# A change to a kernel

A Trainium2 kernel in raw Bass. Each change is traced through the code before it is run; then its result is given, and at the end why.

## The inputs

From the reference program:

~~~python
D_MODEL = 1024
BATCH = 1
SEQ = 1024
DEPTH = 1
DEC_BATCH = 8
DEC_SEQ = 4
PAST_LEN = 4096
PAGE_SIZE = 128
D_CONV = D_MODEL // 2
CONV_WIDTH = 3
N_HEADS = 8
HEAD_DIM = 64
D_ATTN = N_HEADS * HEAD_DIM
Q_BLOCK = 128
FORGET_BIAS_INIT = 3.0
N_MEM = 256
N_XHEADS = 4
XHEAD_DIM = 128
D_XATTN = N_XHEADS * XHEAD_DIM
N_GROUPS = 4
EXPERTS_PER_GROUP = 8
N_EXPERTS = N_GROUPS * EXPERTS_PER_GROUP
TOP_K = 2
D_EXPERT = D_MODEL // 2
ROW_BLOCK = 128
D_IN = 3 * D_CONV + 3 * D_ATTN + N_HEADS + 2 * D_MODEL
RMS_EPS = 1e-6
kernel_name = 'hybrid_conv_fox_hmoe_step'
~~~

The reference program's inputs, by name, type and shape:

~~~text
x_prompt: float32 [1, 1024, 1024]
x_sample: float32 [8, 4, 1024]
cache_k: float32 [1, 320, 128, 8, 64]
cache_v: float32 [1, 320, 128, 8, 64]
cache_logf: float32 [1, 320, 128, 8]
cache_mem_k: float32 [1, 8, 256, 4, 128]
cache_mem_v: float32 [1, 8, 256, 4, 128]
state_conv: float32 [1, 8, 2, 512]
page_table: int32 [8, 32]
mem_prompt: float32 [1, 256, 1024]
norm_mix: float32 [1, 1024]
w_in: float32 [1, 1024, 5128]
b_forget: float32 [1, 8]
conv_w: float32 [1, 3, 512]
conv_b: float32 [1, 512]
w_up_conv: float32 [1, 512, 1024]
w_up_attn: float32 [1, 512, 1024]
w_mix_out: float32 [1, 1024, 1024]
norm_xattn: float32 [1, 1024]
norm_mem: float32 [1, 1024]
w_xq: float32 [1, 1024, 512]
w_xk: float32 [1, 1024, 512]
w_xv: float32 [1, 1024, 512]
w_xo: float32 [1, 512, 1024]
norm_ffn: float32 [1, 1024]
w_router_group: float32 [1, 1024, 4]
w_router_expert: float32 [1, 4, 1024, 8]
w_expert_gate: float32 [1, 32, 1024, 512]
w_expert_up: float32 [1, 32, 1024, 512]
w_expert_down: float32 [1, 32, 512, 1024]
norm_final: float32 [1024]
~~~

## The kernel

This version passes the check below. Parts that the changes do not touch are left out, as marked.

~~~python
from contextlib import ExitStack
import numpy as np
import concourse.bass as bass
from concourse import mybir
F32 = mybir.dt.float32
F32R = mybir.dt.float32r
BF16 = mybir.dt.bfloat16
I32 = mybir.dt.int32
U32 = mybir.dt.uint32
ALU = mybir.AluOpType
ACT = mybir.ActivationFunctionType
AX = mybir.AxisListType.X
ds = bass.ds
P = 128
D = 1024
KD = D // P
SEQ = 1024
DB, DS = 8, 4
NS = DB * DS
NT = SEQ + NS
PT = SEQ // P
TILES = PT + 1
DC = D // 2
KC = DC // P
H, HD = 8, 64
DA = H * HD
QH = DS * H
PAST, PAGE = 4096, 128
PAGES = PAST // PAGE
# ... lines 30 to 41 left out
NEG = -1e30
# ... lines 43 to 55 left out
C_ID, C_CAUSAL, C_BEFORE, C_PAGES, C_MASK = 0, P, 2 * P, 3 * P, 4 * P
C_DIAG = C_MASK + DB * NS
# ... lines 58 to 66 stand in the diff
    c[:, C_ID:C_ID + P] = np.eye(P)
    c[:, C_CAUSAL:C_CAUSAL + P] = np.where(r[None, :] <= r[:, None], 0.0, NEG)
# ... lines 69 to 71 left out
    hq, s = np.arange(QH), np.arange(NS)
    own = (s[None, None, :] // DS == np.arange(DB)[None, :, None]) & (s[None, None, :] % DS <= (hq % DS)[:, None, None])
    c[:QH, C_MASK:C_MASK + DB * NS] = np.where(own, 0.0, NEG).reshape(QH, -1)
    c[:, C_DIAG:C_DIAG + DA] = (r % QH // DS)[:, None] == (np.arange(DA) // HD)[None, :]
# ... lines 76 to 83 stand in the diff
class Results:
    def __init__(self, full, by_act, by_dve):
        self.full, self.by = full, {"act": by_act, "dve": by_dve}
        self.order, self.index, self.count = [], {}, {"act": 0, "dve": 0}
        self.where, self.before, self.latest, self.turn = [], [], {}, {}
    def add(self, reader, *tag, banks=tuple(range(8))):
        self.count[reader] += 1
        self.index[tag] = len(self.order)
        self.turn[banks] = self.turn.get(banks, -1) + 1
        place = banks[self.turn[banks] % len(banks)]
        self.where.append(place)
        self.before.append(self.latest.get(place))
        self.latest[place] = len(self.order)
        self.order.append((reader, self.count[reader]))
    def bank(self, *tag):
        return self.where[self.index[tag]]
    def pe_free(self, pe, *tag):
        e = self.before[self.index[tag]]
        if e is not None:
            reader, n = self.order[e]
            pe.wait_ge(self.by[reader], n)
    def made(self, eng, *tag):
        eng.wait_ge(self.full, self.index[tag] + 1)
    def read(self, eng, *tag):
        reader, n = self.order[self.index[tag]]
        eng.wait_ge(self.by[reader], n)
def build_program(nc, t):
    ctx = ExitStack()
    with ctx:
# ... lines 113 to 118 left out
        def at(name, shape, offset, dt=F32):
            return nc.alloc_sbuf_tensor_at(name, shape, dt, offset=offset).ap()
        def new(name, shape, dt=F32):
            n = 4 if dt != BF16 else 2
            for s in shape[1:]:
                n *= s
            return at(name, shape, area(n), dt)
        def sem(name):
            return ctx.enter_context(nc.semaphore(name))
        consts = new("consts", [P, CW])
        ident = consts[:, C_ID:C_ID + P]
        identb = new("identb", [P, P], BF16)
        causalb = new("causalb", [P, P], BF16)
        a_gain = area(D * 4)
# ... lines 133 to 137 left out
        pages = new("pages", [1, DB * PAGES], I32)
# ... lines 139 to 144 left out
        memKT = at("memKT", [P, XH, NMEM], a_mem)
# ... lines 146 to 151 stand in the diff
        ring = [at(f"ring{s}", [P, KD, 512], a_ring + s * KD * 512 * 4) for s in range(2)]
# ... lines 153 to 179 left out
        def bank(n):
            return ps[n // 2][:, (n % 2) * 512:(n % 2) * 512 + 512]
# ... lines 182 to 188 left out
        after = at("after", [P, 2, H, PAGE], w + 5 * 4096)
        ptot = at("ptot", [P, 2, H], w + 7 * 4096)
        pgi = at("pgi", [P, 2], w + 7 * 4096 + 64, I32)
        early = [at(f"early{s}", [P, KD, 256], a_ring + s * 8192) for s in range(2)]
        early_k = at("early_k", [P, KD, 512], a_ring + 16384)
# ... lines 194 to 231 stand in the diff
        diff4 = at("diff4", [P, HK, HT], w)
# ... lines 233 to 319 left out
        x3_d = nc.dram_tensor("x3_d", (NT, D), F32, kind="Internal").ap()
# ... lines 321 to 327 stand in the diff
        mem_in = sem("mem_in")
# ... lines 329 to 331 left out
        tail_got, abs_ready, ln_ready, lf_ready, neg_ready = (
# ... lines 333 to 340 stand in the diff
        xn_stored, qk_ready, tail_stored = (sem(n) for n in ("xn_stored", "qk_ready", "tail_stored"))
        xn_in = [sem(f"xn_in{n}") for n in range(COLS)]
        k_in = [sem(f"k_in{s}") for s in range(2)]
        v_in = [sem(f"v_in{s}") for s in range(4)]
        rev_in = [sem(f"rev_in{p}") for p in range(2)]
# ... lines 346 to 353 stand in the diff
        XA_ORDER = (PT, 4, 0, 5, 1, 6, 2, 7, 3)
# ... lines 355 to 380 left out
        R = Results(sem("result_full"), sem("read_by_act"), sem("read_by_dve"))
# ... lines 382 to 401 left out
        PROMPT0, PROMPT_SLOTS, KOUT0 = 29, 43, 30
# ... lines 403 to 409 stand in the diff
            n = (UNITS[k][1] + 1) * P
            return [(ch, c0, min(n, c0 + 512)) for ch, c0 in enumerate(range(0, n, 512))]
# ... lines 412 to 415 left out
        def halves(n):
# ... lines 417 to 428 stand in the diff
                R.add("dve", "po", NU - 1, banks=(4,))
            for k, p in halves(n):
# ... lines 431 to 434 left out
                for g, j0, nj in turn_groups(k, p):
# ... lines 436 to 460 stand in the diff
        for i in range(2):
# ... lines 462 to 600 left out
        class StepNorm:
# ... lines 602 to 623 left out
            def dve_root(self, dve, k):
                part = self.stat[:, self.parts[k][0]:self.parts[k][1]]
# ... lines 626 to 652 left out
        N_POOL = t["cache_k"].shape[0]
# ... lines 654 to 667 left out
        LOADS = {"c0": (conv_columns(0), ("sq", NSU - 1)), "c1": (conv_columns(1), ("po", NU - 1)),
# ... lines 669 to 676 left out
        def ring_load(sp, name):
            n = RING[name]
            src, after = LOADS[name]
# ... lines 680 to 695 left out
        def samples(row):
            return row[:, HALO + SEQ:UW].rearrange("p (b s) -> p b s", b=DB)
# ... lines 698 to 710 stand in the diff
        def memory_rows(h, odd):
# ... lines 712 to 717 left out
        def _(sp):
# ... lines 719 to 721 left out
            sp.dma_start(gain, t["norm_mix"].to_broadcast([P, D])).then_inc(gain_in, 16)
            load_x(6), load_x(5)
            sp.dma_start(consts, t["consts"]).then_inc(consts_in, 16)
# ... lines 725 to 729 left out
            sp.dma_start(pages, t["pages"]).then_inc(tables_in, 16)
            with nc.allow_non_contiguous_dma("page numbers, one per partition"):
                sp.dma_start(pgi, t["pages"].rearrange("a (g p) -> p (a g)", g=2)).then_inc(tables_in, 16)
            sp.dma_start(convp, t["convp"]).then_inc(tables_in, 16)
            early_load(1, O_Q)
            sp.dma_start(early_k, w3(t["w_in"], O_K)).then_inc(early_k_in, 16)
            with nc.allow_non_contiguous_dma("8 columns of w_in"):
                sp.dma_start(wfz, w3(t["w_in"], O_FZ, H)).then_inc(early_k_in, 16)
            sp.wait_ge(tables_in, 48)
            R.read(sp, "nmix", 0, 0), R.read(sp, "nmix", 0, 1)
            def load_unit(n):
                for p, page in enumerate(unit_pages(sp, n)):
# ... lines 742 to 751 stand in the diff
                for p in range(2):
# ... lines 753 to 755 left out
                    sp.dma_start(negk[hp % 2][p], neg_d[2 * hp + p:2 * hp + p + 1, 0:SEQ].to_broadcast([P, SEQ])
# ... lines 757 to 763 stand in the diff
                load_unit(n)
                if n % SU == 6 and n < (DB - 1) * SU:
                    load_rev(n // SU + 1)
# ... lines 767 to 772 stand in the diff
# ... lines 773 to 793 left out
# ... lines 794 to 800 stand in the diff
            R.read(sp, "pick")
            sp.wait_ge(gain_used, 1)
            sp.dma_start(gain, t["norm_mem"].to_broadcast([P, D])).then_inc(gain_in, 16)
# ... lines 804 to 821 left out
            sp.dma_start(gain, t["norm_xattn"].to_broadcast([P, D])).then_inc(gain_in, 16)
# ... lines 823 to 830 left out
            sp.dma_start(resid[0:NS, PT, :], t["x"][SEQ:NT, :]).then_inc(x_in[PT], 16)
# ... lines 832 to 898 left out
        def _(pe):
# ... lines 900 to 913 left out
            def turn(tag, pieces):
# ... lines 915 to 931 left out
            def do_item(kind, a, b):
# ... lines 933 to 940 left out
                else:
                    pe.wait_ge(early_in[a // 2], 16 if kind == "q" else 48)
                    early_product(kind, a, b, early_columns(a))
            for f in range(KC):
# ... lines 945 to 951 stand in the diff
# ... lines 952 to 964 left out
            def prompt_scores(k, ch):
# ... lines 966 to 968 left out
                for p in range(2):
                    rows = slice(p * HD, (p + 1) * HD)
# ... lines 971 to 1001 left out
            def new_scores():
                pe.wait_ge(qk_ready, 2)
                pe.wait_ge(side_ready, Q_READY)
                R.pe_free(pe, "snew")
                for b in range(DB):
                    for c in range(KC):
# ... lines 1008 to 1018 stand in the diff
                R.pe_free(pe, "sq", n)
                for x in range(4):
# ... lines 1021 to 1052 stand in the diff
                pe.wait_ge(side_ready, PICK_READY)
# ... lines 1054 to 1058 left out
                last.then_inc(R.full, 1)
# ... lines 1060 to 1065 stand in the diff
                    weigh_prompt(NU - 1)
                for k, p in halves(n):
# ... lines 1068 to 1070 left out
                        prompt_scores(k + 1, p)
# ... lines 1072 to 1081 stand in the diff
                if KOUT0 <= n < KOUT0 + TILES:
                    i = n - KOUT0
                    turn(("kout", i), lambda b: [(b[0:rows_of(i), c * P:(c + 1) * P], kT[:, c, i * P:i * P + rows_of(i)])
# ... lines 1085 to 1097 stand in the diff
                    last = nc.tensor.matmul(bank(R.bank(name, f, q))[:, 0:QT], weight[:, k], src[:, k, cols], start=k == 0,
                                            stop=k == HK - 1)
                last.then_inc(R.full, 1)
            def conv_blocks(name, f, q, ring_name, sums, x):
# ... lines 1102 to 1108 left out
                pe.wait_ge(wsum_ready, sums + 1)
# ... lines 1110 to 1119 left out
            pe.wait_ge(xn_in[1], 16)
# ... lines 1121 to 1129 stand in the diff
                    pick_own()
# ... lines 1131 to 1486 left out
        def _(act):
            def copy(tag, dst, src, scale=1.0, last=True):
                R.made(act, *tag)
                ins = nc.scalar.activation(dst, src(bank(R.bank(*tag))), ACT.Copy, scale=scale)
                if last:
                    ins.then_inc(R.by["act"], 1)
# ... lines 1493 to 1520 left out
            nc.scalar.activation(qs, qT[:, :, SEQ:NT], ACT.Copy).then_inc(qk_ready, 1)
# ... lines 1522 to 1524 left out
            nc.scalar.activation(ks, kT[:, :, SEQ:NT], ACT.Copy).then_inc(qk_ready, 1)
# ... lines 1526 to 1529 left out
            def exp_prompt(k, p):
                act.wait_ge(f_max, k + 1)
                n = (UNITS[k][1] + 1) * P
                nc.scalar.activation(prob[k % 2][p][:, 0:n], prob[k % 2][p][:, 0:n], ACT.Exp, bias=fneg[:, k % 2, p:p + 1],
                                     accum_out=fsum[:, k % 2, p:p + 1]).then_inc(f_exp, 1)
# ... lines 1535 to 1538 left out
            def exp_pages(b):
                act.wait_ge(s_max, b + 1)
                act.wait_ge(side_ready, SNEW_READY)
                for r in range(2):
# ... lines 1543 to 1559 stand in the diff
                    if p == 0:
# ... lines 1561 to 1566 left out
                if KOUT0 <= n < KOUT0 + TILES:
# ... lines 1568 to 1584 stand in the diff
            for x, (f, q) in enumerate(BQ):
# ... lines 1586 to 1769 left out
            for x, i in enumerate(FIN):
# ... lines 1771 to 1777 left out
                nc.scalar.activation(ss[:, 5, i:i + 1], ss[:, 4, i:i + 1], ACT.Sqrt, scale=1.0 / D, bias=epsc).then_inc(fin_root, 1)
        @block.vector
        def _(dve):
# ... lines 1781 to 1784 left out
            dve.sem_inc(made_up, 1)
# ... lines 1786 to 1801 left out
            dve.sem_inc(gain_used, 1)
            dve.wait_ge(consts_in, 16), dve.wait_ge(tables_in, 48)
# ... lines 1804 to 1806 left out
            dve.wait_ge(past_in, 32)
# ... lines 1808 to 1814 stand in the diff
                    gates = past[:, g, :].rearrange("p (s h) -> p h s", h=H)[:, h, :]
                    nc.vector.tensor_tensor_scan(after[:, g, h, 0:PAGE - 1][:, ::-1],
# ... lines 1817 to 1824 left out
            dve.sem_inc(R.by["dve"], 2)
            dve.sem_inc(after_ready, 1)
# ... lines 1827 to 1834 left out
            def spread_queries(b):
                for g in range(4):
                    rows = slice(g * 32, (g + 1) * 32)
                    nc.vector.tensor_copy(
                        qblk[b % 2].rearrange("p e (x q g) -> p e x q g", x=3, g=4)[rows, :, 0:3:2, :, g],
# ... lines 1840 to 1860 stand in the diff
                    dve.wait_ge(ln_ready, 1)
                    nc.vector.scalar_tensor_tensor(lf[:, 2, :], lf[:, 0, :], 0.0, lf[:, 1, :], ALU.min, ALU.subtract
# ... lines 1863 to 1876 left out
            def take_new():
                dve.wait_ge(nd_in, 16)
                nc.vector.tensor_tensor(nbias, consts[0:QH, C_MASK:C_MASK + DB * NS].rearrange("p (b s) -> p b s", b=DB),
# ... lines 1880 to 1895 stand in the diff
                nc.vector.tensor_copy(lfo[0:NS, PT, :], b[0:NS, PT * H:TILES * H]).then_inc(R.by["dve"], 1)
                dve.drain()
            def biased(k, ch):
                c0, c1 = chunks(k)[ch][1:]
                for p in range(2):
                    if k == 0:
                        dve.wait_ge(neg_stored, 16), dve.wait_ge(xn_stored, 16)
# ... lines 1903 to 1908 left out
                    nc.vector.tensor_tensor_reduce(out=prob[k % 2][p][:, c0:c1], in0=bank(p)[:, 0:c1 - c0],
                                                   in1=negk[k // PT % 2][p][:, c0:c1], scale=1.0, scalar=-3e38, op0=ALU.add, op1=ALU.max,
                                                   accum_out=ftop[:, k % 2, p, ch:ch + 1]).then_inc(R.by["dve"], 1)
# ... lines 1912 to 1924 left out
            def take_prompt(k):
# ... lines 1926 to 1928 left out
# ... lines 1929 to 1959 stand in the diff
                nc.vector.tensor_tensor(masked, bank(6), consts[:, C_DIAG:C_DIAG + DA], ALU.mult).then_inc(R.by["dve"], 1)
# ... lines 1961 to 2010 stand in the diff
                nc.vector.tensor_tensor(diff3[:, :, c], xnT[:, HK:KD, f], xnT[:, 0:HK, f], ALU.subtract)
# ... lines 2012 to 2017 left out
                nc.vector.tensor_tensor(diff4[:, :, c], xnT[:, HK:KD, n], sum2[:, :, c], ALU.subtract).then_inc(diffs_ready, 1)
            def conv_sums(ring_name, f, n):
# ... lines 2020 to 2030 left out
                nc.vector.tensor_tensor(rest, right, less, ALU.subtract).then_inc(wsum_ready, 1)
# ... lines 2032 to 2066 left out
            for x, (f, q) in enumerate(CQ):
# ... lines 2068 to 2076 left out
                                                   second[:, QT - NS:QT].rearrange("p (b s) -> p b s", b=DB), ALU.mult)
# ... lines 2078 to 2100 stand in the diff
                        last = nc.vector.tensor_copy(samples(uT[:, c, :])[:, :, 0:HALO], bank(R.bank("halo"))[
# ... lines 2102 to 2106 left out
                if x == 4:
                    R.made(dve, "pick")
                    for half in range(2):
                        rows = slice(half * HD, (half + 1) * HD)
# ... lines 2111 to 2554 left out
            for x, i in enumerate(FIN_PE):
                for k in range(2):
                    nc.vector.tensor_scalar(shares[x][k], ident, wgt[:, k, i:i + 1], None, ALU.mult).then_inc(fin_diag, 1)
# ... lines 2558 to 2582 left out
        def _(pool):
# ... lines 2584 to 2588 left out
            pool.wait_ge(tables_in, 48)
# ... lines 2590 to 2599 stand in the diff
                elif n >= VS:
                    pool.wait_ge(kt_ready, NSU - 1 + n - MORE_VS)
# ... lines 2602 to 2614 stand in the diff
            for n in range(VS, NSU):
# ... lines 2616 to 2751 left out
~~~

## The check

Each version is built for the chip and then run in the instruction-level simulator with its race detector on. The run must end, and the outputs must be finite and agree with the reference within bounds. A version can fail by a data race, a semaphore race, a deadlock, NaN or inf, wrong values, a read of memory that it has not written, or a refusal by the build. The simulator fills memory that was never written with NaN and refuses most reads of bytes that still belong to an earlier tile.

## Change 1, to the kernel above

~~~diff
--- before.py
+++ after.py
@@ -58,9 +58,7 @@
 C_SAME = C_DIAG + DA
 C_IOTA = C_SAME + QH
 C_TOK = C_IOTA + BLK
-C_SPREAD = C_TOK + TILES
-C_ONLY = C_SPREAD + P
-CW = C_ONLY + 1
+CW = C_TOK + TILES
 def constants():
     c = np.zeros((P, CW), np.float32)
     r = np.arange(P)
@@ -76,8 +74,6 @@
     c[:, C_SAME:C_SAME + QH] = (r % QH)[:, None] == np.arange(QH)[None, :]
     c[:, C_IOTA:C_IOTA + BLK] = np.arange(BLK)
     c[:, C_TOK:C_TOK + TILES] = r[:, None] + P * np.arange(TILES)[None, :]
-    c[:QH, C_SPREAD:C_SPREAD + P] = 4 * hq[:, None] == r[None, :]
-    c[:, C_ONLY] = np.where(r % 4 == 0, 0.0, NEG)
     return c
 def rev_selectors():
     return np.zeros((1, 1), np.float32)
@@ -146,6 +142,7 @@
         memV = at("memV", [P, 2, XH * XD], a_mem + XH * NMEM * 4)
         qs = new("qs", [P, KC, NS])
         ks = new("ks", [P, KC, NS])
+        sraw1 = new("sraw1", [P, PAGE])
         a_norm = area(KD * NT * 4)
         xnT = at("xnT", [P, KD, NT], a_norm)
         a_ring = area(2 * KD * 512 * 4)
@@ -194,38 +191,37 @@
         SU = PAGES // 4
         LAG = SU + 2
         NBLK = DA // 32
-        kt = [at(f"kt{s}", [P, NBLK, PAGE], a_ring + 16384 + s * 8192) for s in range(2)]
+        kt = [at(f"kt{s}", [P, 4, NBLK, 32], a_ring + 16384 + s * 8192) for s in range(2)]
         kraw = [at(f"kraw{s}", [P, 4, DA], a_o + s * 8192) for s in range(2)]
         VS, MORE_VS = 2, DB * SU - SU - 2
         vpage = [at("vpage0", [P, 4, DA], a_mem), at("vpage1", [P, 4, DA], w + 5 * 4096)] + kraw
         rev = [at(f"rev{p}", [P, SU * PAGE], w + p * 4096) for p in range(2)]
         qgrp = at("qgrp", [P, KC, 2, 2, NS], w + 2 * 4096)
-        qblk = [at(f"qblk{p}", [P, 2 * KC, 48], w + 2 * 4096 + 2048 if p == 0 else a_gain + 2048) for p in range(2)]
+        qblk = [at(f"qblk{p}", [P, 2 * KC, 48], place) for p, place in enumerate((w + 2 * 4096 + 2048, a_gain + 2048))]
+        sraw = [at("sraw0", [P, PAGE], w + 2 * 4096 + 3584), sraw1]
+        qnew = at("qnew", [P, KC, DB, QH], w + 4 * 4096)
         sprob = [at(f"sprob{p}", [P, SU * PAGE], w + (3 + p) * 4096) for p in range(2)]
-        qnew = at("qnew", [P, KC, DB, QH], w + 4 * 4096)
         sprobT = at("sprobT", [P, SU, P], w + 7 * 4096)
         w2 = w + (PAST + NS) * 4
         w3_ = w + 8 * 4096
-        snew = at("snew", [P, DB, NS], w3_)
+        snew = at("snew", [QH, DB, NS], w3_)
         nbias = at("nbias", [QH, DB, NS], w3_ + 1024)
         own = at("own", [P, DB, HD], w3_ + 2048)
-        sown = at("sown", [QH, DB, NS], w3_ + 2048)
-        pnew = [at(f"pnew{p}", [P, NS], w3_ + 4096 + p * 128) for p in range(2)]
+        pnew = [at(f"pnew{p}", [QH, NS], w3_ + 4096 + p * 128) for p in range(2)]
         pnewT = [at(f"pnewT{p}", [NS, QH], w3_ + 4352 + p * 128) for p in range(2)]
         nd = at("nd", [QH, NS], w3_ + 4608)
         tops = at("tops", [P, DB, SU + 1], w3_ + 4736)
         sums = at("sums", [P, DB, 3], w3_ + 5024)
         a_s = a_u + KC * NT * 4
-        negmax, total = (at(n, [P, DB], a_s + x * 32) for x, n in enumerate(("negmax", "total")))
+        negmax, total, part = (at(n, [P, DB], a_s + x * 32) for x, n in enumerate(("negmax", "total", "part")))
+        crest = at("crest", [QH, 4], a_s + 96)
         ftop = at("ftop", [P, 2, 2, 2], a_s + 128)
         fstat = at("fstat", [P, 3, 2, 2], a_s + 160)
         fneg, fsum, frec = (fstat[:, x] for x in range(3))
         masked = at("masked", [P, DA], a_gain)
         pick = at("pick", [P, DB, QH], a_gain + 2048)
-        weighed = at("weighed", [DB, P], a_gain + 2048)
-        parts = at("parts", [DB, P], a_gain + 2560)
-        share = at("share", [DB, P], a_gain + 3072)
-        least = at("least", [DB, QH], a_gain + 3584)
+        gathered = at("gathered", [QH, 4, DB], a_gain + 3072)
+        whole = at("whole", [QH, DB], a_gain + 3200)
         onesw = at("onesw", [P, HD], a_gain + 3712)
         HK, HT, QT = KD // 2, NT // 2, NT // 4
         diff3, sum2 = (at(n, [P, HK, HT], a_v + x * HK * HT * 4) for x, n in enumerate(("diff3", "sum2")))
@@ -321,7 +317,7 @@
         lists_d = nc.dram_tensor("lists_d", (P, 3, NB), I32, kind="Internal").ap()
         xn_d = nc.dram_tensor("xn_d", (P, KD, NT), F32, kind="Internal").ap()
         y_d = nc.dram_tensor("y_d", (2 * NT + 1, D), F32, kind="Internal").ap()
-        rev_d = nc.dram_tensor("rev_d", (DB, H, PAST), F32, kind="Internal").ap()
+        rev_d = nc.dram_tensor("rev_d", (4, H, DB * PAGES * 32), F32, kind="Internal").ap()
         neg_d = nc.dram_tensor("neg_d", (H, NT), F32, kind="Internal").ap()
         consts_in, gain_in, gain_used = sem("consts_in"), sem("gain_in"), sem("gain_used")
         x_in = [sem(f"x_in{i}") for i in range(TILES)]
@@ -333,8 +329,8 @@
             sem(n) for n in ("tail_got", "abs_ready", "ln_ready", "lf_ready", "neg_ready"))
         stage_stored = [sem(f"stage_stored{p}") for p in range(2)]
         neg_stored, stored = sem("neg_stored"), sem("stored")
-        past_in, tables_in, totals_ready, after_ready, rev_stored = (
-            sem(n) for n in ("past_in", "tables_in", "totals_ready", "after_ready", "rev_stored"))
+        past_in, tables_in, after_ready, rev_stored = (sem(n) for n in ("past_in", "tables_in", "after_ready", "rev_stored"))
+        TOTALS_READY, AFTER_READY = 1, 2
         early_in, early_k_in = [sem(f"early_in{s}") for s in range(2)], sem("early_k_in")
         negk_in = [[sem(f"negk_in{d}{p}") for p in range(2)] for d in range(2)]
         f_max, f_exp, f_diag = sem("f_max"), sem("f_exp"), sem("f_diag")
@@ -346,8 +342,8 @@
         nd_in, v_stored, v_used = sem("nd_in"), sem("v_stored"), sem("v_used")
         s_max, s_exp = sem("s_max"), sem("s_exp")
         side_ready = sem("side_ready")
-        Q_READY, SOWN_READY, SNEW_READY, TOTAL_READY, SHARE_IN, PART_READY, PICK_READY = range(1, 8)
-        kt_ready = sem("kt_ready")
+        Q_READY, SNEW_READY, PICK_READY = range(1, 4)
+        kt_ready, st_ready = sem("kt_ready"), sem("st_ready")
         upw_in, mixed = [sem(f"upw_in{p}") for p in range(2)], sem("mixed")
         diffs_ready, wsum_ready, gate_ready = sem("diffs_ready"), sem("wsum_ready"), sem("gate_ready")
         xr_in, rows_done = [sem(f"xr_in{p}") for p in range(2)], sem("rows_done")
@@ -403,7 +399,7 @@
         def items(n):
             first = n + min((n + 1) // 2, 6)
             return ITEMS[first:first + (2 if n < 12 and n % 2 == 0 else 1)]
-        TURNS = (2, 3, 7)
+        TURNS = (2, 7)
         UNITS = [(hp, i) for hp in range(H // 2) for i in (0, 7, 1, 6, 2, 5, 3, 4)]
         NU, NSU = len(UNITS), DB * SU
         def chunks(k):
@@ -417,12 +413,11 @@
             return [(x // 2, x % 2) for x in range(2 * NU) if PROMPT0 + x * PROMPT_SLOTS // (2 * NU) == n]
         def add_scores(k, ch):
             R.add("dve", "ps", k, ch, 0, banks=(0,)), R.add("dve", "ps", k, ch, 1, banks=(1,))
-        def add_probs(b):
-            for r in range(3):
-                R.add("act", "st", b, r, banks=TURNS)
         for n in range(NSU + LAG):
             if n < NSU:
-                R.add("dve", "sq", n, banks=(5,))
+                R.add("act", "sq", n, banks=(5,))
+            if 0 < n <= NSU:
+                R.add("dve", "sp", n - 1, banks=(3,))
             if n == PROMPT0 - 1:
                 add_scores(0, 0)
             if n == END:
@@ -436,25 +431,19 @@
                     R.add("act", "pt", k, p, g, banks=TURNS)
             for item in items(n):
                 R.add("act", *item, banks=(0, 1, 4))
-            if n == 4:
+            if n == 5:
                 R.add("dve", "snew", banks=TURNS)
-            if n == 5:
-                R.add("dve", "sown", banks=TURNS)
                 R.add("dve", "lf", banks=(0, 1, 4))
             if KOUT0 <= n < KOUT0 + TILES:
                 R.add("act", "kout", n - KOUT0, banks=TURNS)
             if n >= LAG and (n - LAG) % SU == SU - 1:
                 R.add("dve", "so", (n - LAG) // SU, banks=(6,))
-            if SU < n < NSU + SU and n % SU == 1:
-                add_probs(n // SU - 1)
-        R.add("dve", "turn", banks=(5,))
         CQ = [(f, q) for f in range(KC) for q in range(2)]
         BQ = CQ[:KC]
         for x, (f, q) in enumerate(CQ):
             for m in "1267543":
                 R.add("act" if m == "1" else "dve", "c" + m, f, q, banks=(0, 1, 2, 3, 7) if x <= 4 else tuple(range(8)))
             if x == 2:
-                R.add("dve", "back", banks=(5,))
                 R.add("dve", "halo", banks=(0, 1, 2, 3, 7))
             if x == 4:
                 R.add("dve", "pick", banks=(4,))
@@ -698,13 +687,13 @@
         def apart(eng):
             eng.sem_inc(passed, 1)
         def unit_pages(eng, n):
-            return [eng.value_load(pages[0:1, ds(n // SU * PAGES + p * SU + n % SU, 1)], min_val=0, max_val=N_POOL - 1) for p in range(4)]
+            return [eng.value_load(pages[0:1, ds(n * 4 + p, 1)], min_val=0, max_val=N_POOL - 1) for p in range(4)]
         def value_place(n):
             return n % VS if n < MORE_VS else (n - MORE_VS + VS) % 4
         def values_in(n):
             return sum(value_place(m) == value_place(n) for m in range(n))
         def load_keys(eng, n, p, page):
-            eng.dma_start(kraw[n % 2][p * 32:(p + 1) * 32], t["cache_k"][ds(page, 1)].rearrange("a (s c) d -> (a s) c d", c=4)
+            eng.dma_start(kraw[n % 2][:, p, :], t["cache_k"][ds(page, 1)].rearrange("a s d -> (a s) d")
                           ).then_inc(k_in[n % 2], 16)
         def joined(i):
             return ps[FIN_PE.index(i)][:, :] if i in FIN_PE else resid[:, i, :]
@@ -742,10 +731,9 @@
                     load_keys(sp, n, p, page)
             def load_rev(b):
                 if b >= 2:
-                    R.read(sp, "sq", (b - 2) * SU + SU - 1)
-                for j in range(4):
-                    sp.dma_start(rev[b % 2][j::4, :], rev_d[b, :, j * SU * PAGE:(j + 1) * SU * PAGE]
-                                 .unsqueeze(1).to_broadcast([H, DS, SU * PAGE])).then_inc(rev_in[b % 2], 16)
+                    R.read(sp, "sp", (b - 2) * SU + SU - 1)
+                sp.dma_start(rev[b % 2], rev_d.rearrange("g h x -> (g h) x")[:, b * SU * PAGE:(b + 1) * SU * PAGE]
+                             .unsqueeze(1).to_broadcast([4 * H, DS, SU * PAGE])).then_inc(rev_in[b % 2], 16)
             def slot_after(k):
                 return PROMPT0 + 2 * k * PROMPT_SLOTS // (2 * NU) + 4
             def load_negk(hp):
@@ -757,7 +745,7 @@
                                  ).then_inc(negk_in[hp % 2][p], 16)
             load_unit(0), load_unit(1)
             sp.dma_start(xn_d, xnT).then_inc(xn_stored, 16)
-            sp.wait_ge(rev_stored, 16 * DB)
+            sp.wait_ge(rev_stored, 16 * 8)
             load_rev(0)
             for n in range(2, NSU):
                 sp.wait_ge(kt_ready, n - 1)
@@ -767,6 +755,9 @@
                 if n == 7:
                     R.made(sp, "q", 1, 1)
                     early_load(0, O_V)
+                if n == 8:
+                    sp.wait_ge(neg_stored, 16)
+                    sp.dma_start(nd, neg_d[:, SEQ:NT].unsqueeze(1).to_broadcast([H, DS, NS])).then_inc(nd_in, 16)
                 if n == 9:
                     R.made(sp, "q", 3, 1)
                     early_load(1, O_V)
@@ -794,7 +785,7 @@
             sp.wait_ge(stage_stored[0], 16 * 5), sp.wait_ge(stage_stored[1], 16 * 4)
             ring_load(sp, "c1")
             sp.dma_start(halo, t["state_conv"]).then_inc(mem_in, 16)
-            R.made(sp, "st", DB - 1, 1)
+            sp.wait_ge(st_ready, DB)
             sp.dma_start(mem, t["mem_prompt"].rearrange("(i p) d -> p i d", p=P)).then_inc(mem_in, 16)
             R.made(sp, "so", DB - 1)
             sp.wait_ge(v_stored, 32)
@@ -945,7 +936,7 @@
                 pe.wait_ge(early_in[f // 2], 16)
                 early_product("q", f, COLS - 1, early_columns(f))
                 if f == 2:
-                    pe.wait_ge(totals_ready, 1)
+                    pe.wait_ge(after_ready, TOTALS_READY)
                     for g in range(2):
                         R.pe_free(pe, "later", g)
                         nc.tensor.matmul(bank(R.bank("later", g))[:, 0:H], consts[:, C_PAGES:C_PAGES + P], ptot[:, g, :],
@@ -1008,11 +999,6 @@
                         last = nc.tensor.matmul(bank(R.bank("snew"))[0:QH, b * NS:(b + 1) * NS], qnew[:, c, b, :], ks[:, c, :],
                                                 start=c == 0, stop=c == KC - 1)
                 last.then_inc(R.full, 1)
-            def spread_new():
-                pe.wait_ge(side_ready, SOWN_READY)
-                R.pe_free(pe, "sown")
-                nc.tensor.matmul(bank(R.bank("sown"))[:, 0:DB * NS], consts[0:QH, C_SPREAD:C_SPREAD + P],
-                                 sown.rearrange("p b s -> p (b s)"), start=True, stop=True).then_inc(R.full, 1)
             def sample_scores(n):
                 b = n // SU
                 pe.wait_ge(kt_ready, n + 1)
@@ -1021,32 +1007,25 @@
                     first = x // 2 * 16
                     for j in range(KC):
                         last = nc.tensor.matmul(bank(5)[j * 32:(j + 1) * 32, 0:PAGE], qblk[b % 2][:, 2 * j + x % 2, first:first + 32],
-                                                kt[n % 2][:, 4 * j + x, :], start=x == 0, stop=x == 3)
+                                                kt[n % 2][:, :, 4 * j + x, :], start=x == 0, stop=x == 3)
                 last.then_inc(R.full, 1)
-            def turn_sample_probs(b):
-                for r in range(2):
-                    pe.wait_ge(s_exp, b * 3 + r + 1)
-                    R.pe_free(pe, "st", b, r)
-                    for j in range(4):
-                        u = r * 4 + j
-                        last = nc.tensor.transpose(bank(R.bank("st", b, r))[:, j * P:(j + 1) * P],
-                                                   sprob[b % 2][:, u * PAGE:(u + 1) * PAGE], ident)
-                    last.then_inc(R.full, 1)
-                pe.wait_ge(s_exp, b * 3 + 3)
-                R.pe_free(pe, "st", b, 2)
-                nc.tensor.transpose(bank(R.bank("st", b, 2))[0:NS, 0:P], pnew[b % 2], ident).then_inc(R.full, 1)
+            def sort_scores(n):
+                R.read(pe, "sq", n)
+                R.pe_free(pe, "sp", n)
+                for g in range(4):
+                    last = nc.tensor.matmul(bank(3)[g * QH:(g + 1) * QH, 0:PAGE], ident[:, g:P:4], sraw[n % 2], start=True, stop=True)
+                last.then_inc(R.full, 1)
             def weigh_pages(n):
                 b, u = n // SU, n % SU
                 pe.wait_ge(v_in[value_place(n)], 64 * values_in(n) + 64)
-                R.read(pe, "st", b, 0 if u < 4 else 1)
+                pe.wait_ge(st_ready, b + 1)
                 if u == 0:
                     R.pe_free(pe, "so", b)
                 for j in range(4):
-                    last = nc.tensor.matmul(bank(6)[j * QH:(j + 1) * QH, :], sprobT[:, u, j::4],
+                    last = nc.tensor.matmul(bank(6)[j * QH:(j + 1) * QH, :], sprobT[:, u, j * QH:(j + 1) * QH],
                                             vpage[value_place(n)][:, j, :], start=u == 0, stop=u == SU - 1 and j > 0)
                 last.then_inc(v_used, 1)
                 if u == SU - 1:
-                    R.read(pe, "st", b, 2)
                     nc.tensor.matmul(bank(6)[0:QH, :], pnewT[b % 2], vtok[0:NS, PT, :], start=False, stop=True
                                      ).then_inc(R.full, 1)
             def pick_own():
@@ -1060,6 +1039,8 @@
             for n in range(NSU + LAG):
                 if n < NSU:
                     sample_scores(n)
+                if 0 < n <= NSU:
+                    sort_scores(n - 1)
                 if n == PROMPT0 - 1:
                     prompt_scores(0, 0)
                 if n == END:
@@ -1072,10 +1053,8 @@
                     turn_probs(k, p)
                 for item in items(n):
                     do_item(*item)
-                if n == 4:
+                if n == 5:
                     new_scores()
-                if n == 5:
-                    spread_new()
                     pe.wait_ge(lf_ready, 1)
                     turn(("lf",), lambda b: [(b[0:rows_of(i), i * H:(i + 1) * H], lf[:, 2, i * P:i * P + rows_of(i)])
                                              for i in range(TILES)])
@@ -1085,13 +1064,6 @@
                                                  for c in range(KC)])
                 if n >= LAG:
                     weigh_pages(n - LAG)
-                if SU < n < NSU + SU and n % SU == 1:
-                    turn_sample_probs(n // SU - 1)
-            pe.wait_ge(s_max, DB)
-            pe.wait_ge(side_ready, TOTAL_READY)
-            R.pe_free(pe, "turn")
-            nc.tensor.transpose(bank(5)[0:DB, 0:P], negmax, ident)
-            nc.tensor.transpose(bank(5)[0:DB, P:2 * P], total, ident).then_inc(R.full, 1)
             def blocks(name, f, q, weight, src, cols):
                 R.pe_free(pe, name, f, q)
                 for k in range(HK):
@@ -1121,9 +1093,6 @@
             for x, (f, q) in enumerate(CQ):
                 conv_blocks("c", f, q, f"c{f // 2}", f, x)
                 if x == 2:
-                    pe.wait_ge(side_ready, PART_READY)
-                    R.pe_free(pe, "back")
-                    nc.tensor.transpose(bank(5)[:, 0:DB], parts, ident[0:DB, 0:DB]).then_inc(R.full, 1)
                     pe.wait_ge(mem_in, 32)
                     turn(("halo",), lambda b: [(b[:, c * 2 * DB:(c + 1) * 2 * DB], halo[:, c * P:(c + 1) * P]) for c in range(KC)])
                 if x == 4:
@@ -1543,17 +1512,19 @@
                     x = sprob[b % 2][:, r * 512:(r + 1) * 512]
                     nc.scalar.activation(x, x, ACT.Exp, bias=negmax[:, b:b + 1], accum_out=sums[:, b, r:r + 1]
                                          ).then_inc(s_exp, 1)
-                nc.scalar.activation(pnew[b % 2], snew[:, b, :], ACT.Exp, bias=negmax[:, b:b + 1],
-                                     accum_out=sums[:, b, 2:3]).then_inc(s_exp, 1)
-            def copy_sample_probs(b):
-                for r in range(2):
-                    copy(("st", b, r), sprobT[:, r * 4:(r + 1) * 4, :], lambda x: x.rearrange("p (j x) -> p j x", j=4))
-                copy(("st", b, 2), pnewT[b % 2], lambda x: x[0:NS, 0:P:4])
+                nc.scalar.activation(pnew[b % 2], snew[:, b, :], ACT.Exp, bias=negmax[0:QH, b:b + 1],
+                                     accum_out=sums[0:QH, b, 2:3]).then_inc(s_exp, 1)
+            def copy_scores(n):
+                if n >= 2:
+                    R.made(act, "sp", n - 2)
+                copy(("sq", n), sraw[n % 2], lambda b: b[:, 0:PAGE])
             act.wait_ge(abs_ready, 1)
             nc.scalar.activation(lf[:, 1, :], lf[:, 1, :], ACT.Exp, scale=-1.0)
             act.drain()
             nc.scalar.activation(lf[:, 1, :], lf[:, 1, :], ACT.Ln, bias=1.0).then_inc(ln_ready, 1)
             for n in range(NSU + LAG):
+                if n < NSU:
+                    copy_scores(n)
                 if n == PROMPT0 - 1:
                     exp_prompt(0, 0)
                 for k, p in halves(n):
@@ -1568,17 +1539,12 @@
                     copy_key_rows(n - KOUT0)
                 if SU <= n < NSU + SU and n % SU == 0:
                     exp_pages(n // SU - 1)
-                if SU < n < NSU + SU and n % SU == 1:
-                    copy_sample_probs(n // SU - 1)
             def keep_first(name, f, q, after):
                 if after is not None:
                     R.read(act, *after)
                 copy((name, f, q), kept_c, lambda b: b[:, 0:QT])
             for x, (f, q) in enumerate(CQ):
                 keep_first("c1", f, q, ("c6", *CQ[x - 1]) if x else None)
-                if x == 1:
-                    act.wait_ge(side_ready, SHARE_IN)
-                    nc.scalar.activation(share, share, ACT.Exp).then_inc(s_exp, 1)
                 if x == 6:
                     n_mem.act_stats(act, lambda i: mem[:, i, :], lambda i: act.wait_ge(mem_in, 32))
             n_mem.act_copy(act, memT)
@@ -1808,7 +1774,7 @@
             for g in range(2):
                 nc.vector.tensor_reduce(ptot[:, g, :], past[:, g, :].rearrange("p (s h) -> p h s", h=H), AX, ALU.add)
             dve.drain()
-            dve.sem_inc(totals_ready, 1)
+            dve.sem_inc(after_ready, 1)
             nc.vector.memset(after[:, :, :, PAGE - 1:PAGE], 0.0)
             for g in range(2):
                 for h in range(H):
@@ -1840,21 +1806,22 @@
                         qgrp[rows, :, :, :, b * DS:(b + 1) * DS].rearrange("p j e x q -> p (j e) x q"))
                 dve.drain()
             nc.vector.memset(qnew, 0.0)
+            nc.vector.memset(tops, NEG)
             for p in range(2):
                 nc.vector.memset(qblk[p], 0.0)
+            nc.vector.memset(sums, 0.0)
             dve.drain()
             dve.wait_ge(qk_ready, 1)
-            for g in range(4):
-                for r in range(4):
-                    nc.vector.tensor_copy(qgrp[g * 32:(g + 1) * 32, :, r % 2, r // 2, :], qs[r * 32:(r + 1) * 32])
-            dve.drain()
-            spread_queries(0)
             for c in range(KC):
                 for half in range(2):
                     rows, at_ = slice(half * HD, (half + 1) * HD), (2 * c + half) * DS
                     nc.vector.tensor_copy(qnew[rows, c, :, at_:at_ + DS],
                                           qs[rows, c, :].rearrange("p (b q) -> p b q", b=DB))
-            dve.drain()
+            for g in range(4):
+                for r in range(4):
+                    nc.vector.tensor_copy(qgrp[g * 32:(g + 1) * 32, :, r % 2, r // 2, :], qs[r * 32:(r + 1) * 32])
+            dve.drain()
+            spread_queries(0)
             dve.sem_inc(side_ready, 1)
             def take_forget(step):
                 if step == 0:
@@ -1880,16 +1847,10 @@
                                         nd.unsqueeze(1).to_broadcast([QH, DB, NS]), ALU.add)
                 dve.drain()
                 R.made(dve, "snew")
-                nc.vector.tensor_tensor(sown, bank(R.bank("snew"))[0:QH, 0:DB * NS].rearrange("p (b s) -> p b s", b=DB), nbias,
+                nc.vector.tensor_tensor(snew, bank(R.bank("snew"))[0:QH, 0:DB * NS].rearrange("p (b s) -> p b s", b=DB), nbias,
                                         ALU.add).then_inc(R.by["dve"], 1)
                 dve.drain()
-                dve.sem_inc(side_ready, 1)
-            def take_spread():
-                R.made(dve, "sown")
-                nc.vector.tensor_scalar(snew, bank(R.bank("sown"))[:, 0:DB * NS].rearrange("p (b s) -> p b s", b=DB),
-                                        consts[:, C_ONLY:C_ONLY + 1], None, ALU.add).then_inc(R.by["dve"], 1)
-                dve.drain()
-                nc.vector.tensor_reduce(tops[:, :, SU:SU + 1], snew, AX, ALU.max).then_inc(side_ready, 1)
+                nc.vector.tensor_reduce(tops[0:QH, :, SU:SU + 1], snew, AX, ALU.max).then_inc(side_ready, 1)
                 R.made(dve, "lf")
                 b = bank(R.bank("lf"))
                 nc.vector.tensor_copy(lfo[:, 0:PT, :], b[:, 0:PT * H].rearrange("p (i h) -> p i h", i=PT))
@@ -1929,31 +1890,39 @@
                 dve.drain()
                 nc.vector.tensor_tensor(oT[:, hp, i * P:(i + 1) * P], bank(4)[:, 0:P], masked[:, 0:P], ALU.mult
                                         ).then_inc(R.by["dve"], 1)
-            def turn_keys(n, half):
+            def turn_keys(n):
                 if n >= NSU:
                     return
-                if half == 0:
-                    dve.wait_ge(k_in[n % 2], 64 * (n // 2 + 1))
-                    if n >= 2:
-                        R.made(dve, "sq", n - 2)
-                last = nc.vector.transpose(
-                    kt[n % 2].rearrange("p e (s c) -> p c e s", c=4)[:, 2 * half:2 * half + 2],
-                    kraw[n % 2][:, 2 * half:2 * half + 2, :].rearrange("p c (e x) -> p c e x", x=32))
-                if half:
-                    last.then_inc(kt_ready, 1)
+                dve.wait_ge(k_in[n % 2], 64 * (n // 2 + 1))
+                if n >= 2:
+                    R.made(dve, "sq", n - 2)
+                for x in range(2):
+                    last = nc.vector.transpose(kt[n % 2].rearrange("p c e s -> p (c e s)")[:, x * 1024:(x + 1) * 1024],
+                                               kraw[n % 2].rearrange("p c d -> p (c d)")[:, x * 1024:(x + 1) * 1024])
+                last.then_inc(kt_ready, 1)
             def join_scores(n):
                 b, u = n // SU, n % SU
                 if u == 0:
-                    dve.wait_ge(rev_in[b % 2], 64 * (b // 2 + 1))
-                    if b >= 2:
-                        R.made(dve, "st", b - 2, 1)
-                R.made(dve, "sq", n)
-                nc.vector.tensor_tensor_reduce(out=sprob[b % 2][:, u * PAGE:(u + 1) * PAGE], in0=bank(5)[:, 0:PAGE],
+                    dve.wait_ge(rev_in[b % 2], 16 * (b // 2 + 1))
+                R.made(dve, "sp", n)
+                nc.vector.tensor_tensor_reduce(out=sprob[b % 2][:, u * PAGE:(u + 1) * PAGE], in0=bank(3)[:, 0:PAGE],
                                                in1=rev[b % 2][:, u * PAGE:(u + 1) * PAGE], scale=1.0, scalar=-3e38,
                                                op0=ALU.add, op1=ALU.max, accum_out=tops[:, b, u:u + 1]).then_inc(R.by["dve"], 1)
                 if u == SU - 1:
                     dve.drain()
-                    nc.vector.tensor_reduce(negmax[:, b:b + 1], tops[:, b, :], AX, ALU.max, negate=True).then_inc(s_max, 1)
+                    for g in range(4):
+                        nc.vector.tensor_reduce(crest[:, g:g + 1], tops[g * QH:(g + 1) * QH, b, :], AX, ALU.max)
+                    dve.drain()
+                    for g in range(4):
+                        last = nc.vector.tensor_reduce(negmax[g * QH:(g + 1) * QH, b:b + 1], crest, AX, ALU.max, negate=True)
+                    last.then_inc(s_max, 1)
+            def turn_sample_probs(b):
+                dve.wait_ge(s_exp, 3 * b + 3)
+                if b:
+                    dve.wait_ge(v_used, b * SU)
+                flat = sprobT.rearrange("p u x -> p (u x)")
+                nc.vector.transpose(flat, sprob[b % 2])
+                nc.vector.transpose(pnewT[b % 2], pnew[b % 2]).then_inc(st_ready, 1)
             def mask_own(b):
                 R.made(dve, "so", b)
                 dve.drain()
@@ -1961,50 +1930,46 @@
                 dve.drain()
                 last = nc.vector.tensor_reduce(own[:, b, :], masked.rearrange("p (h d) -> p d h", h=H), AX, ALU.add)
                 dve.drain()
-            for n in range(2):
-                turn_keys(n, 0), turn_keys(n, 1)
+            turn_keys(0), turn_keys(1)
             for n in range(NSU + LAG):
-                if n < NSU:
-                    join_scores(n)
-                    if n % SU == 0 and n + SU < NSU:
-                        spread_queries(n // SU + 1)
-                turn_keys(n + 2, 0)
+                if 0 < n <= NSU:
+                    join_scores(n - 1)
+                if n % SU == 0 and n + SU < NSU:
+                    spread_queries(n // SU + 1)
                 if n == PROMPT0 - 1:
                     biased(0, 0)
                 if n == END:
                     take_prompt(NU - 1)
                 if n < 3:
-                    turn_keys(n + 2, 1)
                     take_forget(n)
-                    continue
-                for x, (k, p) in enumerate(halves(n)):
+                for k, p in halves(n):
                     if p == 0 and k:
                         take_prompt(k - 1)
                     if k + 1 < NU and p < len(chunks(k + 1)):
                         biased(k + 1, p)
-                    if x == 0:
-                        turn_keys(n + 2, 1)
                     if p == 1:
                         invert_sums(k)
-                if not halves(n):
-                    turn_keys(n + 2, 1)
-                if n == 4:
+                if n == 5:
                     take_new()
-                if n == 5:
-                    take_spread()
+                if SU < n < NSU + SU and n % SU == 1:
+                    turn_sample_probs(n // SU - 1)
+                turn_keys(n + 2)
                 if n > 2 * SU and n % SU == 1:
                     mask_own(n // SU - 2)
-            dve.wait_ge(s_exp, 3 * DB)
-            nc.vector.tensor_reduce(total, sums, AX, ALU.add).then_inc(side_ready, 1)
-            def by_group(rows):
-                return rows.rearrange("b (x g) -> b x g", g=4)
-            def each_group(rows):
-                return rows.unsqueeze(2).to_broadcast([DB, QH, 4])
-            R.made(dve, "turn")
-            nc.vector.tensor_reduce(least, by_group(bank(5)[0:DB, 0:P]), AX, ALU.min)
-            dve.drain()
-            nc.vector.tensor_tensor(by_group(share), each_group(least), by_group(bank(5)[0:DB, 0:P]), ALU.subtract
-                                    ).then_inc(side_ready, 1)
+            nc.vector.tensor_reduce(total, sums, AX, ALU.add)
+            dve.drain()
+            for g in range(4):
+                nc.vector.tensor_copy(gathered[:, g, :], total[g * QH:(g + 1) * QH, :])
+            dve.drain()
+            nc.vector.tensor_reduce(whole, gathered.rearrange("p g b -> p b g"), AX, ALU.add)
+            dve.drain()
+            nc.vector.reciprocal(whole, whole)
+            dve.drain()
+            for g in range(4):
+                nc.vector.tensor_copy(part[g * QH:(g + 1) * QH, :], whole)
+            dve.drain()
+            nc.vector.tensor_tensor(pick, consts[:, C_SAME:C_SAME + QH].unsqueeze(1).to_broadcast([P, DB, QH]),
+                                    part.unsqueeze(2).to_broadcast([P, DB, QH]), ALU.mult).then_inc(side_ready, 1)
             near, far = slice(0, HT), slice(HT, NT)
             def input_differences(q):
                 c, n, f = slice(q * QT, (q + 1) * QT), quarter(0, q), quarter(1, q)
@@ -2078,23 +2043,7 @@
                 conv_joins("c", f, q, conv_near, conv_far)
                 if q == 0 and f + 1 < KC:
                     conv_sums(f"c{(f + 1) // 2}", f + 1, f + 1)
-                if x == 1:
-                    dve.wait_ge(s_exp, 3 * DB + 1)
-                    nc.vector.tensor_tensor(weighed, share, bank(5)[0:DB, P:2 * P], ALU.mult).then_inc(R.by["dve"], 1)
-                    dve.drain()
-                    nc.vector.tensor_reduce(least, by_group(weighed), AX, ALU.add)
-                    dve.drain()
-                    nc.vector.reciprocal(least, least)
-                    dve.drain()
-                    nc.vector.tensor_tensor(parts.rearrange("b (g x) -> b x g", g=4), by_group(share), each_group(least),
-                                            ALU.mult).then_inc(side_ready, 1)
                 if x == 2:
-                    R.made(dve, "back")
-                    nc.vector.tensor_tensor(pick, consts[:, C_SAME:C_SAME + QH].unsqueeze(1).to_broadcast([P, DB, QH]),
-                                            bank(5)[:, 0:DB].unsqueeze(2).to_broadcast([P, DB, QH]), ALU.mult
-                                            ).then_inc(R.by["dve"], 1)
-                    dve.drain()
-                    dve.sem_inc(side_ready, 1)
                     R.made(dve, "halo")
                     nc.vector.memset(uT[:, :, 0:HALO], 0.0)
                     for c in range(KC):
@@ -2590,10 +2539,11 @@
             for g in range(2):
                 pool.indirect_dma_start(past[:, g, :], None, t["cache_logf"],
                                         bass.IndirectOffsetOnAxis(ap=pgi[:, g:g + 1].bitcast(U32), axis=0)).then_inc(past_in, 16)
-            pool.wait_ge(after_ready, 1)
-            for b in range(DB):
-                pool.dma_start(rev_d[b].rearrange("h (j s) -> j h s", j=PAGES),
-                               after[b % 4 * PAGES:(b % 4 + 1) * PAGES, b // 4]).then_inc(rev_stored, 16)
+            pool.wait_ge(after_ready, AFTER_READY)
+            for half in range(2):
+                for g in range(4):
+                    pool.dma_start(rev_d[g].rearrange("h (x s) -> x h s", s=32)[half * P:(half + 1) * P],
+                                   after[:, half, :, g * 32:(g + 1) * 32]).then_inc(rev_stored, 16)
             def load_values(n):
                 if values_in(n):
                     pool.wait_ge(v_used, max(m for m in range(n) if value_place(m) == value_place(n)) + 1)
@@ -2602,13 +2552,11 @@
                 for p, page in enumerate(unit_pages(pool, n)):
                     pool.dma_start(vpage[value_place(n)][:, p, :], t["cache_v"][ds(page, 1)].rearrange("a s d -> (a s) d")
                                    ).then_inc(v_in[value_place(n)], 16)
-            pool.wait_ge(rev_stored, 16 * DB)
+            pool.wait_ge(rev_stored, 16 * 8)
             for n in range(VS):
                 load_values(n)
             pool.wait_ge(neg_ready, 1)
             pool.dma_start(neg_d, lf[:, 3, :]).then_inc(neg_stored, 16)
-            pool.wait_ge(neg_stored, 16)
-            pool.dma_start(nd, neg_d[:, SEQ:NT].unsqueeze(1).to_broadcast([H, DS, NS])).then_inc(nd_in, 16)
             R.read(pool, "lf")
             store(t["lf_prompt"].rearrange("(i p) h -> p i h", p=P), lfo[:, 0:PT, :])
             store(t["lf_sample"], lfo[0:NS, PT, :])
~~~

### Trace

1. Hunks in order.
- Constants: `C_SPREAD` and `C_ONLY` go, so `CW` shrinks by 129 columns.
- New SBUF: `sraw1` (512 B) as its own area, and `sraw0` at w+8192+3584. `kt` becomes [P,4,16,32]. `snew` and `pnew` shrink to 32 partitions. `part`, `crest`, `gathered` and `whole` are new.
- DRAM and semaphores: `rev_d` becomes (4,8,8192). `totals_ready` merges into `after_ready`, `side_ready` has 3 stages, and `st_ready` is new.
- Results table: `sq` is read by act; `sp` is new in bank 3; `TURNS` is (2,7); `st`, `sown`, `turn` and `back` go.
- Loads: `unit_pages` uses `n * 4 + p`, `load_keys` brings whole pages, `load_rev` is one DMA, and `nd` moves to SP at n==8.
- PE gains `sort_scores`, and ACT gains `copy_scores`.
- DVE: `turn_keys` is whole and late, `join_scores` is one step later, `turn_sample_probs` moves here, and the normalisation is new.
- Pool: 8 `rev_d` stores.

2. Space and overlap. `qgrp` is 4·2·2·32·4 = 2048 B and `qblk0` is 8·48·4 = 1536 B, ending at +3584. `sraw0` fills 3584..4096 and meets `sprob0` at w+3·4096. `crest` is at a_s+96..112, below `ftop` at 128. `pick` ends at a_gain+3072, `gathered` at 3200 and `whole` at 3232, below `onesw` at 3712. `consts` loses 516 B and `sraw1` adds 512 B, so growth is not an issue.

3. Does the score layout agree end to end? `kraw[:, p, :]` has the token on the partition. The 32x32 block transpose gives kt[32g+d, p, e, s] = key of page p, token 32g+s, dimension 32e+d. `qblk` rows of group g hold queries only in columns with that g, so bank 5 row 4·hq+g, column 32p+s, is the score of token 32g+s. All four j quadrants are written. `ident[:, g:P:4]` moves row 4·hq+g to row 32g+hq of bank 3.
`rev` row is (g,h,q) = 32g+4h+q; its column in b is 32·(page in b)+s, and unit u covers pages 4u..4u+3, so column 128u+32p+s. The store puts partition x of `after[:, half]` at page half·128+x, matching `pages[n*4+p]`. They agree.

4. Probabilities. The block transpose of `sprob` gives sprobT[32g+s, u, 32p+hq]. `weigh_pages` takes columns j·32.. and `vpage[:, j, :]` of page 4n+j with tokens on partitions. The contraction is right. `pnewT` is the plain 32x32 transpose of `pnew`.

5. Result order. The table adds sq n, sp n-1, halves, items, then snew and lf at n==5, kout, so. PE issues `sample_scores`, `sort_scores`, halves, items, `new_scores`, lf, kout, `weigh_pages`. DVE reads sp, prompt results, snew, lf, so. ACT reads sq first, then halves and kout; the item line is left out. The last sp, 63, is added, issued and read at n=64. Counts agree.

6. Is the loop sq → sraw → sp closed safely? `copy_scores(n)` waits for `sp` n-2 made before rewriting `sraw[n % 2]`. `sort_scores` waits `R.read(pe, "sq", n)`, the copy's completion. `R.pe_free(pe, "sp", n)` waits for join n-1. Bank 3 has left `TURNS`, so nobody else holds it until the conv results, whose `before` entry is sp 63. The PSUM skill page says two engines on one bank and quadrant collide; these waits keep them apart.

7. Start of the loop. ACT waits `abs_ready` before its first copy. DVE iteration 0 runs `take_forget(0)` without a join, then `turn_keys(2)`, which needs sq 0 made by PE and the keys of unit 2. Iteration 1 joins unit 0 after ACT is released. No cycle shows.

8. Suspected deadlock: `take_new` at DVE n==5 waits `nd_in`, but SP issues `nd` only at its n==8 after `sp.wait_ge(kt_ready, n - 1)`, that is 7. `turn_keys(n + 2)` comes after `take_new`, so before it DVE has turned units 0, 1 and 2..6 (iterations 0..4): seven increments. The wait for 7 is just met. Unit 7 is not needed. SP at n==6 issues `load_rev(1)` without a wait, since b<2. At n==7 it waits for q 1,1. With DVE stopped at 5, PE still completes n=6: sq 6 has kt_ready 7, and sort 5 needs join 4, which precedes `take_new`. That covers 11 items; the `ITEMS` order is left out. `neg_stored` follows `neg_ready` from `take_forget`, run in iterations 0..2, and before that Pool waits for `rev_stored` (128) and issues the two first value loads. It closes with no margin.

9. Second suspected deadlock: `turn_sample_probs(b)` at DVE n=8b+9 waits `v_used` 8b, whose last increment is weigh 8b-1 at PE n=8b+9. PE reaches it needing kt_ready 8b+10 (DVE iteration 8b+7) and join 8b+7 (iteration 8b+8). DVE's own prompt work of iteration 8b+9 precedes the wait. Weigh 8b-1 needs `st_ready` b, already given. For b=7: n=65, unit 55, v_used 56. It closes. `mask_own(0)` at n=17 wants so 0, made at PE n=17 by unit 7; it is met.

10. Buffers reused. `sprob[b % 2]`: the transpose at n=8b+9 comes before join of b+2 at n=8b+17 on the same queue, with the drain of join 8b+15 between them. ACT's exps are covered by `s_exp` 3b+3. `pnewT[b % 2]` was last read by b-2's final matmul, earlier on PE than the v_used increments waited for. `sprob1` shares bytes with `qnew`; join 8 waits for sp 8, whose full count includes snew. `qblk` is rewritten at n=8b after join 8b-1, so its matmuls are done. `kt` waits for sq n-2; `kraw` loads wait `kt_ready` n-1.

11. Unwritten bytes? `tops` column 8 is written only in rows 0..31, and `sums` column 2 likewise. The new memsets of NEG and 0.0, followed by a drain, fill the rest. `snew` reaches ACT through `side_ready` 2, after a drain. Whether earlier users of the `tops` and `sums` bytes are finished at the memset depends on left-out lines.

12. Normalisation. `crest` gathers four group maxima, a drain follows, and `negmax` is written to all groups; the last write raises `s_max`. One maximum then serves all four groups, so plain addition of sums is right. `total`, `gathered`, `whole` and `part` have a drain between each. The removed `s_exp` wait is covered by 24 at n=65. `pick` raises `side_ready` to 3 = `PICK_READY`. It overwrites `qblk1`, whose last matmul precedes join 63.

13. Semaphores. `after_ready` has two DVE increments in order, waited at 1 by PE and 2 by Pool. `rev_in` gets 16 per b and is waited at 16·(b//2+1); load b waits for join (b-2)·8+7, so fills do not mix. `rev_stored` is waited only at its total, 128.

14. Legality. The moving operand `kt[n % 2][:, :, 4 * j + x, :]` is 4x32 strided for 128 output columns; partition steps stay in dim 0 and the output fits a bank. DVE copies across quadrants use 32 partitions starting at multiples of 32. The two-input `pick` starts both inputs at partition 0, as the VectorE page advises. How the builder treats the 3-D moving shape is not shown.

15. Weighing. No fault was found. The riskiest new access is `nd` feeding `take_new`, closed by `kt_ready` reaching exactly 7 through `turn_keys(6)` at DVE iteration 4. Remaining doubt lies in left-out lines: the `ITEMS` order and early users of the memset bytes. The forecast is a pass.

Verdict before the run: it passes the check (chance of passing: 78 in 100).

### Result

The version passed the check. It also gave the right result on a Trainium2 chip.

## Why change 1 passed

A near version failed with a data race:

~~~text
RaceCondition: Single-core race (core 0)
WRITE(sraw1_128) without proper synchronization with prior op WRITE(rev0_122) that updates rev_in0 to 16, but this WRITE only waited on rev_in0 >= 0. The prior op is SDMA packets on HWDGE queue of SP (qSPDynamicHW) engines 0,1,2,3,4,5,6,7,8,9,10,11,12,13,14,15 (#27 on engine 0).
Prior Instruction I-441 :  SP DMACopy wait:S[rev_stored]>=128 out=[dt.float32@rev0_122_set:[[1024, 128], [1, 1], [1, 1024]]] in=[dt.float32@rev_d_set:[[8192, 32], [0, 4], [1, 1024]]] queue=qSPDynamicHW mode=Copy oob_is_err=True cce_op=AluOpType.bypass single_packet=False ant_dge_precooked=False  update:S[rev_in0]+=16
[cut]
~~~

From that version to this one:

~~~diff
--- before.py
+++ after.py
@@ -143,4 +143,5 @@
         qs = new("qs", [P, KC, NS])
         ks = new("ks", [P, KC, NS])
+        sraw1 = new("sraw1", [P, PAGE])
         a_norm = area(KD * NT * 4)
         xnT = at("xnT", [P, KD, NT], a_norm)
@@ -198,5 +199,5 @@
         qgrp = at("qgrp", [P, KC, 2, 2, NS], w + 2 * 4096)
         qblk = [at(f"qblk{p}", [P, 2 * KC, 48], place) for p, place in enumerate((w + 2 * 4096 + 2048, a_gain + 2048))]
-        sraw = [at("sraw0", [P, PAGE], w + 2 * 4096 + 3584), new("sraw1", [P, PAGE])]
+        sraw = [at("sraw0", [P, PAGE], w + 2 * 4096 + 3584), sraw1]
         qnew = at("qnew", [P, KC, DB, QH], w + 4 * 4096)
         sprob = [at(f"sprob{p}", [P, SU * PAGE], w + (3 + p) * 4096) for p in range(2)]
~~~

`copy_scores` waits only for the result table: `R.made(act, "sp", n - 2)` and the copy's own result. That suffices only if no other stream's write to the bytes of `sraw` is left unordered with these copies. The line that keeps the second buffer clear of the views cut from `w` is `sraw1 = new("sraw1", [P, PAGE])`, placed before `a_norm`, ahead of every printed view cut from `w`.

In the near version the same `new` call stood inside the `sraw` list, after `rev` had been set at `w + p * 4096`. Its message names a write of `sraw1` against the DMA that fills `rev0`, with only `rev_in0 >= 0` waited for. The checker's rule for this pair, an ACT write after a write by a DMA on SP's queue, is that two writes to the same bytes need a wait between them, so the buffers shared bytes. The likely reason is that `area` hands out the space at `w` to a late call; `area` and the definition of `w` are left out. Only the place of the allocation differs, and this version passed.

The tightest order also holds. `take_new` needs `nd`, which SP issues only after `kt_ready` reaches 7; units 0, 1 and 2 to 6 give exactly 7 before `take_new`.

The trace in hindsight. The forecast was right. Step 8 decided the main ordering risk: seven `kt_ready` increments precede `take_new`, and SP asks for seven. Step 9 closed the `v_used` wait, up to 56 at n=65. 

Step 1 called `sraw1` its own area and step 2 compared 512 B with 516 B, but neither asked whether the allocation precedes the views at `w`, which is where the near version broke. The order of `ITEMS` (step 8), the earlier users of the `tops` and `sums` bytes (step 11) and the 3-D moving operand (step 14) rested on left-out lines or an unshown builder rule; the passing run settles them for this version, and the chip also gave the right result.

To carry over. When a change adds an allocated buffer to a kernel that also places views at hand-set offsets, check where the allocation call stands relative to the base of those views as well as the buffer's size.
